# Residual rows of the last two token blocks: storing them to DRAM after the mixer and reloading them for the final combine

A Trainium2 kernel in Tile, reviewed for correctness before it was run.

## The reference

~~~python
import jax, jax.numpy as jnp
from jax import lax
import numpy as np
D_MODEL = 1024
BATCH = 1
SEQ = 1024
DEPTH = 1
DEC_BATCH = 8
DEC_SEQ = 4
PAST_LEN = 2048
PAGE_SIZE = 128
HEAD_DIM = 64
ATTN_DIM = D_MODEL // 2
N_Q_HEADS = ATTN_DIM // HEAD_DIM
N_KV_HEADS = N_Q_HEADS // 4
KV_DIM = N_KV_HEADS * HEAD_DIM
CONV_DIM = D_MODEL - ATTN_DIM
CONV_GROUPS = CONV_DIM // HEAD_DIM
CONV_WIDTH = 3
WINDOW = 128
ROPE_THETA = 10000.0
IN_PROJ_DIM = ATTN_DIM + 2 * KV_DIM + 3 * CONV_DIM
N_EXPERT_GROUPS = 4
EXPERTS_PER_GROUP = 8
N_EXPERTS = N_EXPERT_GROUPS * EXPERTS_PER_GROUP
TOP_K_IN_GROUP = 2
EXPERT_HIDDEN = D_MODEL // 2
MOE_BLOCK = 128
RMS_EPS = 1e-5
kernel_name = "hybrid_swa_sink_shortconv_hmoe_step"
def _rmsnorm(x, gain):
    xf = x.astype(jnp.float32)
    xf = xf * lax.rsqrt(jnp.mean(xf * xf, axis=-1, keepdims=True) + RMS_EPS)
    return (xf * gain.astype(jnp.float32)).astype(x.dtype)
def _group_rmsnorm(x, gain, n_groups):
    shp = x.shape
    xg = x.astype(jnp.float32).reshape(shp[:-1] + (n_groups, shp[-1] // n_groups))
    xg = xg * lax.rsqrt(jnp.mean(xg * xg, axis=-1, keepdims=True) + RMS_EPS)
    return (xg.reshape(shp) * gain.astype(jnp.float32)).astype(x.dtype)
def _adaln(c, w_mod, b_mod):
    m = jax.nn.silu(c) @ w_mod + b_mod
    return jnp.split(m[:, None, :], 6, axis=-1)
def _modulated_norm(x, gain, shift, scale):
    return _rmsnorm(x, gain) * (1 + scale) + shift
def _rope(x, pos):
    half = HEAD_DIM // 2
    inv_freq = ROPE_THETA ** (-jnp.arange(half, dtype=jnp.float32) / half)
    ang = pos.astype(jnp.float32)[:, None] * inv_freq[None, :]
    cos = jnp.cos(ang)[None, :, None, :]
    sin = jnp.sin(ang)[None, :, None, :]
    xf = x.astype(jnp.float32)
    x1, x2 = xf[..., :half], xf[..., half:]
    return jnp.concatenate([x1 * cos - x2 * sin, x2 * cos + x1 * sin], axis=-1).astype(x.dtype)
def _mixer_inputs(h, w_in, pos):
    n, s, _ = h.shape
    splits = [ATTN_DIM, ATTN_DIM + KV_DIM, ATTN_DIM + 2 * KV_DIM,
              ATTN_DIM + 2 * KV_DIM + CONV_DIM, ATTN_DIM + 2 * KV_DIM + 2 * CONV_DIM]
    q, k, v, h_conv, gate_b, gate_c = jnp.split(h @ w_in, splits, axis=-1)
    q = _rope(q.reshape(n, s, N_Q_HEADS, HEAD_DIM), pos)
    k = _rope(k.reshape(n, s, N_KV_HEADS, HEAD_DIM), pos)
    v = v.reshape(n, s, N_KV_HEADS, HEAD_DIM)
    return q, k, v, gate_c * h_conv, gate_b
def _sink_attention(q, k, v, q_pos, k_pos, sinks):
    n, nb, nq, _, _ = q.shape
    g = N_Q_HEADS // N_KV_HEADS
    qg = q.reshape(n, nb, nq, N_KV_HEADS, g, HEAD_DIM)
    s = jnp.einsum("nbqkgd,nbskd->nbkgqs", qg, k).astype(jnp.float32) * (HEAD_DIM ** -0.5)
    qp = q_pos[:, :, None]
    kp = k_pos[:, None, :]
    valid = (kp <= qp) & (qp - kp < WINDOW) & (kp >= 0)
    s = jnp.where(valid[None, :, None, None], s, -jnp.inf)
    sink = sinks.astype(jnp.float32).reshape(N_KV_HEADS, g)[None, None, :, :, None, None]
    m = jnp.maximum(jnp.max(s, axis=-1, keepdims=True), sink)
    p = jnp.exp(s - m)
    p = p / (jnp.sum(p, axis=-1, keepdims=True) + jnp.exp(sink - m))
    o = jnp.einsum("nbkgqs,nbskd->nbqkgd", p.astype(v.dtype), v)
    return o.reshape(n, nb * nq, N_Q_HEADS * HEAD_DIM)
def _band_attention(q, k, v, sinks):
    n, s = q.shape[:2]
    nb = s // WINDOW
    qb = q.reshape(n, nb, WINDOW, N_Q_HEADS, HEAD_DIM)
    def band(t):
        tb = t.reshape(n, nb, WINDOW, N_KV_HEADS, HEAD_DIM)
        prev = jnp.concatenate([jnp.zeros_like(tb[:, :1]), tb[:, :-1]], axis=1)
        return jnp.concatenate([prev, tb], axis=2)
    q_pos = jnp.arange(s, dtype=jnp.int32).reshape(nb, WINDOW)
    k_pos = jnp.concatenate([q_pos - WINDOW, q_pos], axis=1)
    return _sink_attention(qb, band(k), band(v), q_pos, k_pos, sinks)
def _depthwise_conv(u_ext, conv_w):
    return lax.conv_general_dilated(
        u_ext, conv_w[:, None, :].astype(u_ext.dtype), window_strides=(1,), padding="VALID",
        dimension_numbers=("NWC", "WIO", "NWC"), feature_group_count=CONV_DIM)
def _hier_moe(h, w_group, b_group, w_expert, b_expert, w_gate, w_up, w_down):
    shp = h.shape
    x = h.reshape(-1, D_MODEL)
    m = x.shape[0]
    lg = (x @ w_group + b_group).astype(jnp.float32)
    pg = jax.nn.softmax(lg, axis=-1)
    grp = jnp.argmax(lg, axis=-1).astype(jnp.int32)
    pg_sel = jnp.take_along_axis(pg, grp[:, None], axis=-1)
    le = (x @ w_expert + b_expert).astype(jnp.float32).reshape(m, N_EXPERT_GROUPS, EXPERTS_PER_GROUP)
    le = jnp.take_along_axis(le, grp[:, None, None], axis=1)[:, 0]
    top_v, top_i = lax.top_k(le, TOP_K_IN_GROUP)
    gate = pg_sel * jax.nn.softmax(top_v, axis=-1)
    expert = grp[:, None] * EXPERTS_PER_GROUP + top_i.astype(jnp.int32)
    a = m * TOP_K_IN_GROUP
    flat_e = expert.reshape(-1)
    order = jnp.argsort(flat_e)
    sorted_e = flat_e[order]
    counts = jnp.bincount(flat_e, length=N_EXPERTS)
    start = jnp.cumsum(counts) - counts
    padded = (counts + MOE_BLOCK - 1) // MOE_BLOCK * MOE_BLOCK
    pend = jnp.cumsum(padded)
    pstart = pend - padded
    dest = pstart[sorted_e] + jnp.arange(a, dtype=jnp.int32) - start[sorted_e]
    n_blocks = -(-(a + N_EXPERTS * (MOE_BLOCK - 1)) // MOE_BLOCK)
    p_rows = n_blocks * MOE_BLOCK
    tok_buf = jnp.full((p_rows,), m, jnp.int32).at[dest].set((order // TOP_K_IN_GROUP).astype(jnp.int32))
    w_buf = jnp.zeros((p_rows,), jnp.float32).at[dest].set(gate.reshape(-1)[order])
    block_e = jnp.minimum(
        jnp.searchsorted(pend, jnp.arange(n_blocks, dtype=jnp.int32) * MOE_BLOCK, side="right"),
        N_EXPERTS - 1)
    x_pad = jnp.concatenate([x, jnp.zeros((1, D_MODEL), x.dtype)], axis=0)
    xb = x_pad[tok_buf].reshape(n_blocks, MOE_BLOCK, D_MODEL)
    def expert_block(args):
        xblk, e = args
        return (jax.nn.silu(xblk @ w_gate[e]) * (xblk @ w_up[e])) @ w_down[e]
    yb = lax.map(expert_block, (xb, block_e))
    y = jnp.zeros((m + 1, D_MODEL), jnp.float32).at[tok_buf].add(
        yb.reshape(p_rows, D_MODEL).astype(jnp.float32) * w_buf[:, None])
    return y[:m].astype(h.dtype).reshape(shp)
def _layer(x, c, pos, k_past, v_past, u_past, p):
    (attn_norm, ffn_norm, w_mod, b_mod, w_in, conv_w, sinks, gn_attn, gn_conv, w_out,
     w_group, b_group, w_expert, b_expert, w_gate, w_up, w_down) = p
    shift_a, scale_a, gate_a, shift_f, scale_f, gate_f = _adaln(c, w_mod, b_mod)
    h = _modulated_norm(x, attn_norm, shift_a, scale_a)
    q, k, v, u, gate_b = _mixer_inputs(h, w_in, pos)
    if k_past is None:
        attn_o = _band_attention(q, k, v, sinks)
        k_all, v_all = k, v
        u_all = jnp.pad(u, ((0, 0), (CONV_WIDTH - 1, 0), (0, 0)))
        keep = min(WINDOW, x.shape[1])
    else:
        keep = k_past.shape[1]
        k_all = jnp.concatenate([k_past, k], axis=1)
        v_all = jnp.concatenate([v_past, v], axis=1)
        k_pos = jnp.concatenate([pos[0] - keep + jnp.arange(keep, dtype=jnp.int32), pos])
        attn_o = _sink_attention(q[:, None], k_all[:, None], v_all[:, None], pos[None], k_pos[None], sinks)
        u_all = jnp.concatenate([u_past, u], axis=1)
    conv_o = gate_b * _depthwise_conv(u_all, conv_w)
    mix = jnp.concatenate([_group_rmsnorm(attn_o, gn_attn, N_Q_HEADS),
                           _group_rmsnorm(conv_o, gn_conv, CONV_GROUPS)], axis=-1) @ w_out
    x = x + gate_a * mix
    h = _modulated_norm(x, ffn_norm, shift_f, scale_f)
    x = x + gate_f * _hier_moe(h, w_group, b_group, w_expert, b_expert, w_gate, w_up, w_down)
    return x, k_all[:, -keep:], v_all[:, -keep:], u_all[:, -(CONV_WIDTH - 1):]
def setup_inputs(seed: int = 0) -> dict:
    key = jax.random.key(seed)
    ks = jax.random.split(key, 25)
    f32 = jnp.float32
    keep = min(WINDOW, PAST_LEN)
    d_in = D_MODEL ** -0.5
    def nrm(k, shape, s):
        return jax.random.normal(k, shape, f32) * s
    return {
        "x_prompt": nrm(ks[0], (BATCH, SEQ, D_MODEL), 1.0),
        "x_sample": nrm(ks[1], (DEC_BATCH, DEC_SEQ, D_MODEL), 1.0),
        "cache_k": nrm(ks[2], (DEPTH, DEC_BATCH, keep, N_KV_HEADS, HEAD_DIM), 1.0),
        "cache_v": nrm(ks[3], (DEPTH, DEC_BATCH, keep, N_KV_HEADS, HEAD_DIM), 1.0),
        "state_conv": nrm(ks[4], (DEPTH, DEC_BATCH, CONV_WIDTH - 1, CONV_DIM), 1.0),
        "c_prompt": nrm(ks[5], (BATCH, D_MODEL), 1.0),
        "c_sample": nrm(ks[6], (DEC_BATCH, D_MODEL), 1.0),
        "attn_norm": 1.0 + nrm(ks[7], (DEPTH, D_MODEL), 0.1),
        "ffn_norm": 1.0 + nrm(ks[8], (DEPTH, D_MODEL), 0.1),
        "w_mod": nrm(ks[9], (DEPTH, D_MODEL, 6 * D_MODEL), 0.5 * d_in),
        "b_mod": nrm(ks[10], (DEPTH, 6 * D_MODEL), 0.02),
        "w_in": nrm(ks[11], (DEPTH, D_MODEL, IN_PROJ_DIM), d_in),
        "conv_w": nrm(ks[12], (DEPTH, CONV_WIDTH, CONV_DIM), CONV_WIDTH ** -0.5),
        "attn_sinks": nrm(ks[13], (DEPTH, N_Q_HEADS), 1.0),
        "out_norm_attn": 1.0 + nrm(ks[14], (DEPTH, ATTN_DIM), 0.1),
        "out_norm_conv": 1.0 + nrm(ks[15], (DEPTH, CONV_DIM), 0.1),
        "w_out": nrm(ks[16], (DEPTH, D_MODEL, D_MODEL), d_in),
        "w_group": nrm(ks[17], (DEPTH, D_MODEL, N_EXPERT_GROUPS), d_in),
        "b_group": nrm(ks[18], (DEPTH, N_EXPERT_GROUPS), 0.01),
        "w_expert": nrm(ks[19], (DEPTH, D_MODEL, N_EXPERTS), d_in),
        "b_expert": nrm(ks[20], (DEPTH, N_EXPERTS), 0.01),
        "w_gate": nrm(ks[21], (DEPTH, N_EXPERTS, D_MODEL, EXPERT_HIDDEN), d_in),
        "w_up": nrm(ks[22], (DEPTH, N_EXPERTS, D_MODEL, EXPERT_HIDDEN), d_in),
        "w_down": nrm(ks[23], (DEPTH, N_EXPERTS, EXPERT_HIDDEN, D_MODEL), EXPERT_HIDDEN ** -0.5),
        "final_norm": 1.0 + nrm(ks[24], (D_MODEL,), 0.1),
    }
def reference(x_prompt, x_sample, cache_k, cache_v, state_conv, c_prompt, c_sample,
              attn_norm, ffn_norm, w_mod, b_mod, w_in, conv_w, attn_sinks,
              out_norm_attn, out_norm_conv, w_out, w_group, b_group, w_expert, b_expert,
              w_gate, w_up, w_down, final_norm):
    pos_p = jnp.arange(x_prompt.shape[1], dtype=jnp.int32)
    pos_s = PAST_LEN + jnp.arange(x_sample.shape[1], dtype=jnp.int32)
    xp, xs = x_prompt, x_sample
    kp_l, vp_l, up_l, ks_l, vs_l, us_l = [], [], [], [], [], []
    for l in range(DEPTH):
        p = (attn_norm[l], ffn_norm[l], w_mod[l], b_mod[l], w_in[l], conv_w[l], attn_sinks[l],
             out_norm_attn[l], out_norm_conv[l], w_out[l], w_group[l], b_group[l],
             w_expert[l], b_expert[l], w_gate[l], w_up[l], w_down[l])
        xp, kp, vp, up = _layer(xp, c_prompt, pos_p, None, None, None, p)
        xs, k_s, v_s, u_s = _layer(xs, c_sample, pos_s, cache_k[l], cache_v[l], state_conv[l], p)
        kp_l.append(kp)
        vp_l.append(vp)
        up_l.append(up)
        ks_l.append(k_s)
        vs_l.append(v_s)
        us_l.append(u_s)
    y_prompt = _rmsnorm(xp, final_norm)
    y_sample = _rmsnorm(xs, final_norm)
    return (y_prompt, y_sample, jnp.stack(kp_l), jnp.stack(vp_l), jnp.stack(up_l),
            jnp.stack(ks_l), jnp.stack(vs_l), jnp.stack(us_l))
_drawn_inputs = setup_inputs
def setup_inputs(seed=0):
    import zlib
    import numpy as np
    out = dict(_drawn_inputs(seed))
    spreads = {}
    factors = {'attn_sinks': 8.0, 'b_group': 25.54, 'b_expert': 24.888, 'out_norm_attn': 2.772}
    for name, (base, spread) in spreads.items():
        noise = np.random.default_rng([zlib.crc32(name.encode()), seed]).standard_normal(out[name].shape)
        drawn = base * np.exp(spread * noise) if base else spread * noise
        out[name] = __import__('jax').numpy.asarray(drawn.astype(out[name].dtype))
    for name, factor in factors.items():
        out[name] = (out[name] * factor).astype(out[name].dtype)
    return out
~~~

## The kernel before

This version deadlocked:

~~~text
DeadlockException: Deadlock detected!
Tile xgh_5270 (needed by I-5333, InstTensorTensor from kernel.py::1400) is waiting for a slot of tag 'x1' of pool 'x1p' (bufs=2); all of that tag's slots are held by x1_4929, x1_5049.
If the tiles on a line above must be live at the same time, raise bufs= for their tag or give some of them another tag.
  line 1623, in kernel: with _tile.TileContext(nc) as tc:
~~~

Parts that the change does not touch are left out, as marked.

~~~python
from contextlib import ExitStack
import numpy as np
import concourse.bass as bass
import concourse.tile as tile
from concourse import mybir
from concourse._compat import with_exitstack
F32 = mybir.dt.float32
F32R = mybir.dt.float32r
BF16 = mybir.dt.bfloat16
F16 = mybir.dt.float16
I32 = mybir.dt.int32
AF = mybir.ActivationFunctionType
OP = mybir.AluOpType
AX = mybir.AxisListType
D = 1024
KC = D // 128
NP_ = 1024
NS = 32
NT = NP_ + NS
NB = 9
THIRD = NT // 3
EPS = 1e-5
NE = 32
HID = 512
RATE = 1.9
SD = 2
HVY = 64
NHS = 32
H0 = 2
AP = (0, 3, 6)
LAG = 1
W0 = 65
WS, WE, W2, WQ, WN = 1, 8, 1, 1, 2
BIG = 1.0e30
NOTOK = 4096
_PIECES = [("ident", 128), ("cos", 9 * 32), ("sin", 9 * 32), ("pmask", 256), ("sm1", 8), ("sm2", 128),
           ("sm3", 32), ("tri", 128), ("rev", 32), ("vtab", 1), ("jtab", 9), ("q4", 1), ("q2", 1), ("t128", 9), ("bo", 2 * 4), ("iota", 288), ("sel9", 9)]
_AT = {}
_NC = 0
# ... lines 40 to 77 left out
def tile_kernel(ctx, tc, A, outs, dbg=None, stop=None):
    nc = tc.nc
    PE, ACT, DVE, POOL, SP = nc.tensor, nc.scalar, nc.vector, nc.gpsimd, nc.sync
    ctx.enter_context(tc.manual_schedule())
    y_p, y_s, nk_p, nv_p, ncv_p, nk_s, nv_s, ncv_s = outs
    per = ctx.enter_context(tc.tile_pool(name="per", bufs=1))
    sm = ctx.enter_context(tc.tile_pool(name="sm", bufs=2))
    dram = ctx.enter_context(tc.tile_pool(name="dram", bufs=1, space=bass.MemoryType.DRAM))
    ps = ctx.enter_context(tc.tile_pool(name="ps", bufs=1, space=bass.MemoryType.PSUM))
    def bank(tag, bufs):
        return ps.tile([128, 512], F32, tag=tag, name=tag, bufs=bufs)
# ... lines 89 to 94 left out
    NCL = _AT["iota"][0]
    con = per.tile([128, NCL], F32, name="con")
# ... lines 97 to 105 left out
    neghalf = per.tile([128, 8], F32, name="neghalf")
    POOL.memset(neghalf, -0.5)
    modbuf = dram.tile([9, 6 * D], F32, name="modbuf")
    h2buf = dram.tile([NT, D], F32, name="h2buf")
    x1buf = dram.tile([NT, D], F32, name="x1buf")
    ybuf = dram.tile([2 * NT, D], F32, name="ybuf")
# ... lines 112 to 115 left out
    def xrows(b):
        return xp[b * 128:(b + 1) * 128, :] if b < 8 else xs
    def toks(b):
        return slice(128 * b, 128 * b + pb(b))
    def third(th):
        return slice(th * THIRD, (th + 1) * THIRD)
    def rstd(ss, n, w, scale, eng=None):
        r = sm.tile([128, 8], F32, name="rstd", bufs=10)
        t = sm.tile([128, 8], F32, name="rs_t", bufs=4)
# ... lines 125 to 137 left out
    ET = mybir.EngineType
    NRAW = 4
    rawp = ctx.enter_context(tc.tile_pool(name="rawp", bufs=NRAW))
# ... lines 141 to 143 left out
    def issue():
        if queue:
# ... lines 146 to 150 left out
            r = rawp.tile([128, 1024], F32, tag="raw", name="raw")
# ... lines 152 to 155 left out
    mM = ctx.enter_context(tc.tile_pool(name="mM", bufs=1))
    M = mM.tile([128, KC, NT], F32, tag="M", name="M")
    p1 = ctx.enter_context(ExitStack())
    mp = p1.enter_context(tc.tile_pool(name="mp", bufs=1))
    st = mp.tile([128, NT], F32, name="st")
    Asc = mp.tile([128, KC, 9], F32, name="Asc")
    Ssh = mp.tile([128, KC, 9], F32, name="Ssh")
    par = mp.tile([128, 28], F32, name="par")
    scT = mp.tile([128, KC, 32], F32, name="scT")
    sink = mp.tile([128, 8], F32, name="sink")
    sinks = mp.tile([128, 2], F32, name="sinks")
    stT = mp.tile([128, 4, 8, 2], F32, name="stT")
    POOL.memset(scT, 0.0)
    sp = ctx.enter_context(tc.tile_pool(name="sp", bufs=1))
    hp = ctx.enter_context(ExitStack())
    hpool = hp.enter_context(tc.tile_pool(name="hpool", bufs=1))
    kTz = [hpool.tile([128, NT], F32, name=f"kTz{g}") for g in range(2)]
    v_all = hpool.tile([128, NB, 128], F32, name="v_all")
# ... lines 174 to 177 left out
    crow = sp.tile([9, D], F32, tag="cc", name="crow")
# ... lines 179 to 184 left out
    tmp = t0.enter_context(tc.tile_pool(name="tmp", bufs=1))
    prow = tmp.tile([28, 128], F32, tag="tcs", name="prow")
# ... lines 187 to 189 left out
    qst = t0.enter_context(tc.tile_pool(name="qst", bufs=1))
    EARLY = (2, 0, 3, 1)
    wqs = [sp.tile([128, 2112], F32R, tag="s", name="wqs", bufs=2) for _ in range(2)]
    wm_h, wm_l = (hpool.tile([128, KC, 512], F32, tag=t_, name="wm_" + t_) for t_ in ("hTh", "hTl"))
    wm_q = [qst.tile([128, 4, 512], F32, tag=t_, name="wm_" + t_) for t_ in ("Wqh1", "Wql")]
# ... lines 195 to 199 left out
    sel = tmp.tile([128, 9], F32, name="sel")
# ... lines 201 to 210 left out
    strow = tmp.tile([16, 512], F32, tag="qk", name="strow")
# ... lines 212 to 249 left out
    xs_t = sp.tile([32, D], F32, tag="cc", name="xs_t")
    def xv(b):
        return M[:, :, toks(b)] if b < 8 else xs_t.rearrange("t (k d) -> t k d", d=128)
    RS = {}
    def x_stat(b):
        n = pb(b)
        sq = tmp.tile([128, KC, 128], BF16, tag="qr", name="xsq")
        ss = sm.tile([128, 1], F32, name="ss", bufs=4)
# ... lines 258 to 261 left out
    def x_turn(b):
# ... lines 263 to 266 left out
        for h in range(2):
            (ACT.copy if h else DVE.tensor_copy)(M[:, 4 * h:4 * h + 4, toks(b)],
                                                 ts[h].rearrange("p (k n) -> p k n", n=128)[:, :, :n])
    MP = {}
    def mod_mm(n, w, done=None):
# ... lines 272 to 280 left out
        else:
            row = tmp.tile([9, 512], F32, name="bmod")
            SP.dma_start(row, bass.AP(tensor=bm_ap.tensor, offset=bm_ap.offset + n * 512, ap=[[0, 9], [1, 512]]))
        part = tmp.tile([128, 512], F32, tag="mpart", name="mpart")
# ... lines 285 to 306 left out
    Wqh = [qst.tile([128, 4, 768], F32R, tag=f"Wqh{h}", name=f"Wqh{h}") for h in range(2)]
    Wql = qst.tile([128, 2048], F32R, tag="Wql", name="Wql")
# ... lines 309 to 325 left out
    def hblock(b, halves=(0, 1)):
        n = pb(b)
        c = slice(4 * halves[0], 4 * halves[-1] + 4)
        kc = 4 * len(halves)
        m = M[:, c, toks(b)]
        if b < 8:
            a, s = Asc[:, c, 0:1].to_broadcast([128, kc, n]), Ssh[:, c, 0:1].to_broadcast([128, kc, n])
            DVE.tensor_tensor(m, m, a, op=OP.mult)
            DVE.tensor_tensor(m, m, s, op=OP.add)
        else:
# ... lines 336 to 338 left out
            DVE.tensor_tensor(m4, m4, s, op=OP.add)
        split(m, hTh[:, c, toks(b)], hTl[:, c, toks(b)])
    QO = {}
    def qkv_part(b, lo, hi):
# ... lines 343 to 346 left out
        for k in range(lo, hi):
            sh, sl = hTh[:, k, toks(b)], hTl[:, k, toks(b)]
            for part, o in enumerate((oq[:n], ok[:n, :256])):
                passes(o, sh, sl, wq("h", k, part), wq("l", k, part), k == 0, k == KC - 1)
# ... lines 351 to 366 left out
    hTh = hpool.tile([128, KC, NT], F32R, tag="hTh", name="hTh")
    hTl = hpool.tile([128, KC, NT], F32R, tag="hTl", name="hTl")
# ... lines 369 to 395 left out
    def qkv(b):
# ... lines 397 to 399 left out
        qk = tmp.tile([128, 640], F32, name="qk")
# ... lines 401 to 404 left out
    def rope(b, qk):
        n = pb(b)
        tcs = tmp.tile([128, 640], F32, name="tcs")
        qr = tmp.tile([128, 640], F32, tag="qr", name="qr")
# ... lines 409 to 422 left out
    def qk_turn(b, qr):
# ... lines 424 to 428 left out
        PE.transpose(t2_[:, 0:n], qr[:n, 512:640], ident[:n, :n])
        ACT.copy(M[:, 0:4, toks(b)], t.rearrange("p (k n) -> p k n", n=128)[:, :, :n])
        for g in range(2):
            ACT.copy(kTz[g][64 * g:64 * g + 64, toks(b)], t2_[64 * g:64 * g + 64, 0:n])
        if b == 7:
            POOL.dma_start(nk_p[0, 0].rearrange("s g d -> s (g d)"), qr[:, 512:640])
# ... lines 435 to 442 left out
    def conv_head():
        r = take(("wc", 0)).rearrange("p (k n) -> p k n", n=128)
        cw = sp.tile([128, 2, 4, 128], F32R, tag="cc", name="cw")
# ... lines 446 to 481 left out
    def w_slot():
        i = ws["n"]
        ws["n"] += 1
        t = sp.tile([128, 2, 1024], F32R, tag="s", name="wf", bufs=2) if i < 2 else ws["wpa"][:, i - 2]
# ... lines 486 to 495 left out
    def mix_split(b, half):
        n = pb(b)
        mixes["n"] += 1
        if mixes["n"] % 5 == 1:
            t = sp.tile([128, 8, 128], F32R, tag="cc", name="mf")
            mh, ml = t[:, 0:4], t[:, 4:8]
        else:
            mh, ml = (fp.tile([128, 4, 128], F32R, name=z, bufs=4) for z in ("mh", "ml"))
        split(M[:, 4 * half:4 * half + 4, toks(b)], mh[:, :, :n], ml[:, :, :n])
        MX[b, half] = mh, ml
    t1 = ctx.enter_context(ExitStack())
    at = t1.enter_context(tc.tile_pool(name="at", bufs=1))
    ncv = at.tile([128, 4, 18], F32, name="ncv")
    kvt = {}
    for nm, o_ in (("cache_k", nk_s), ("cache_v", nv_s)):
        r = sp.tile([128, 8, 128], F32, tag="s" if nm == "cache_k" else "cc", name=nm, bufs=2 if nm == "cache_k" else 1)
# ... lines 512 to 514 left out
    WC = {}
    def conv_split(i):
        r = take(("wc", i)).rearrange("p (k n) -> p k n", n=128) if i else conv_r
        WC[i] = [] if i else [None, None]
        for k2 in range(0 if i else 2, 4):
            wh = at.tile([128, 2, 128], F32R, name="wch", bufs=8)
            wl = at.tile([128, 2, 128], F32R, name="wcl", bufs=8)
# ... lines 522 to 524 left out
    def conv_gen():
        U = CV = HS = None
# ... lines 527 to 543 left out
    def conv_out(i, ct, j, th, o):
        s = third(th)
        if j == 0:
            if th == 0:
                cb["h"] = at.tile([128, NT], F32, name="hs")
            ACT.copy(cb["h"][:, s], o[:, :THIRD])
        elif j == 1:
            HS = cb["h"]
            if th == 0:
                cb["u"] = at.tile([128, 1026 + 48], F32, name="u")
            U = cb["u"]
# ... lines 555 to 566 left out
            CV = cb["cv"] = at.tile([128, NT], F32, name="cv")
# ... lines 568 to 575 left out
    def norm_rstd(b, half):
        n = pb(b)
        t = tp()
        PE.transpose(t[:n, 0:128], st[:, toks(b)], ident)
        return rstd(t[:n, 0:128].rearrange("p (i j) -> p i j", j=32)[:, :, 2 * half:2 * half + 2], n, 8, 1.0, DVE)
    def norm_rows(b, rs, pool):
        n = pb(b)
        rx = pool.tile([128, 8, 64], F32, tag="pt" if pool is at else "rx", name="rx", bufs=4 if pool is at else 2)
        ACT.copy(rx[:n], rs[:n, :, None].to_broadcast([n, 8, 64]))
        return rx
    def norm_apply(b, half, rx):
        n = pb(b)
        t = tp()
        for c in range(4):
            PE.transpose(t[:, c * 128:c * 128 + n], rx[:n, 2 * c:2 * c + 2].rearrange("p a d -> p (a d)"), ident[:n, :n])
        m = M[:, 4 * half:4 * half + 4, toks(b)]
        DVE.tensor_tensor(m, m, t.rearrange("p (k n) -> p k n", n=128)[:, :, :n], op=OP.mult)
    pmask = C("pmask")
    def soft_max(s, snk, w):
        mx = sm.tile([128, 8], F32, name="mx")
        es = sm.tile([128, 8], F32, name="es")
# ... lines 597 to 601 left out
    def soft_exp(z):
        s, mx, es, w = z
        den = sm.tile([128, 8], F32, name="den")
# ... lines 605 to 614 left out
    S_ = {}
    def scores(b):
# ... lines 617 to 619 left out
        s = S_[b] = sp.tile([128, 8, 256], F32, tag="s", name="s", bufs=2)
        for hh in range(4):
            o = sc()
            for g in range(2):
                PE.matmul(o[:, g * 256:g * 256 + nk], M[:, hh, toks(b)], kTz[g][:, k0:k0 + nk], start=True, stop=True)
            DVE.scalar_tensor_tensor(s[:, hh:8:4, :nk], o.rearrange("p (g k) -> p g k", g=2)[:, :, :nk], 0.125,
                                     mk[:, None, :].to_broadcast([128, 2, nk]), op0=OP.mult, op1=OP.add)
            yield
        return soft_max(s[:, :, :nk], sink, 8)
    def values(b):
# ... lines 630 to 632 left out
        for g in range(2):
            for c in range(len(blocks)):
# ... lines 635 to 637 left out
                pts[g, c] = at.tile([128, 512], F32, tag="pt", name="pt", bufs=4)
# ... lines 639 to 641 left out
        for c, kb in enumerate(blocks):
            for g in range(2):
                PE.matmul(o[64 * g:64 * g + 64], v_all[:, kb, g * 64:(g + 1) * 64], pts[g, c],
                          start=c == 0, stop=c == len(blocks) - 1)
        ACT.copy(M[:, 0:4, toks(b)], o.rearrange("p (k n) -> p k n", n=128))
        yield
    def sample_keys():
        kc = at.tile([128, 1024], F32, tag="cv", name="kc")
# ... lines 650 to 656 left out
    def sample_scores():
        kc = kvt["kc"]
        s = S_["s"] = sp.tile([128, 2, NT], F32, tag="s", name="s", bufs=2)
        for g in range(2):
            qz = at.tile([128, 4, 32], F32, name="qz")
# ... lines 662 to 676 left out
    def sample_values():
# ... lines 678 to 681 left out
        for n in range(10):
            if n < 9:
# ... lines 684 to 687 left out
                pt = at.tile([128, 512], F32, tag="pt", name="pt", bufs=4)
# ... lines 689 to 699 left out
    SQ = {}
    def stat_sq(c, th):
        sq = SQ[c, th] = at.tile([128, THIRD], F32, name="sq", bufs=3)
# ... lines 703 to 754 left out
    def conv_state():
        t1_tail = at.tile([18, 512], F32, tag="pt", name="nrow", bufs=4)
# ... lines 757 to 762 left out
    ONW = {W0: lambda: wo_split(0), W0 + 2: lambda: wo_split(1), 70: lambda: mix_split(0, 0)}
# ... lines 764 to 793 left out
    wpa = ctx.enter_context(tc.tile_pool(name="wpa", bufs=1))
    ws["wpa"] = wpa.tile([128, 6, 2, 1024], F32R, tag="wa", name="wa")
    x1p = ctx.enter_context(tc.tile_pool(name="x1p", bufs=1))
    fp = t2.enter_context(tc.tile_pool(name="fp", bufs=1))
    xr = {}
    def load_xr(b):
        xr[b] = fp.tile([128, D], F32, name="xr", bufs=2)
        SP.dma_start(xr[b][:pb(b)], xrows(b))
    w_g, w_u, w_d = A["w_gate"][0], A["w_up"][0], A["w_down"][0]
    GT, DT = {}, {}
# ... lines 804 to 810 left out
    def issue2():
        DT[1].append(rawp.tile([128, 1024], F32, tag="raw", name="raw")[:, None, :])
# ... lines 813 to 817 left out
    def wide(t):
        return t.rearrange("p (g k n) -> p g k n", g=2, n=512)
    def drows(z):
        return [t[:, i] for t in DT[z] for i in range(4 // len(DT[z]))]
    def bc_row(dst, src, off, n=128):
# ... lines 823 to 825 left out
    OUT = {}
# ... lines 827 to 839 left out
    gate_a = fp.tile([128, D], F32, name="gate_a")
    a_f = fp.tile([128, D], F32, name="a_f")
    b_f = fp.tile([128, D], F32, name="b_f")
    ffn = fp.tile([128, D], F32, tag="ffn", name="ffn")
    wr = fp.tile([128, KC, 36], F32, name="wr")
    br = fp.tile([128, 36], F32, name="br")
# ... lines 846 to 873 left out
    out_half(1, 0, stats1)
    wo_split(7)
    bc_row(b_f, modbuf, 3 * D)
    SP.dma_start(wr[:, :, 0:4], A["w_group"][0].rearrange("(k p) n -> p k n", p=128))
    SP.dma_start(wr[:, :, 4:36], A["w_expert"][0].rearrange("(k p) n -> p k n", p=128))
    for nm, a, w in (("b_group", 0, 4), ("b_expert", 4, 32)):
        z = A[nm]
        SP.dma_start(br[:, a:a + w], bass.AP(tensor=z.tensor, offset=z.offset, ap=[[0, 128], [1, w]]))
    room_ = con[:, _AT["cos"][0]:_AT["cos"][0] + 1000]
    iota = room_[:, 384:672]
    vf = room_[:, 672:960].rearrange("p (j e) -> p j e", e=32)
    row1 = room_[:, 960:961]
    SP.dma_start(iota, A["consts"][:, NCL:NCL + 288])
    iota_h = room_[:, 192:336].bitcast(F16)
    POOL.tensor_copy(iota_h, iota)
    POOL.tensor_copy(row1, C("vtab")[:, 0:1])
    POOL.memset(vf, float(NOTOK))
    tri = per.tile([128, 128], BF16, name="tri")
    ones = per.tile([128, 128], BF16, name="ones")
    gates = per.tile([128, NB, 2], F32, name="gates")
    cum = per.tile([128, 32], BF16, name="cum")
    cumn = per.tile([128, 32], F32, name="cumn")
    POOL.memset(ones, 1.0)
    POOL.memset(cumn, 0.0)
    POOL.memset(cum, 0.0)
    rev = C("rev")
    POOL.tensor_copy(tri, C("tri"))
    rows_s = {}
    def sample_rows(step):
        if step == 0:
            for i, off in ((1, 4 * D), (2, 3 * D)):
                rows_s[i] = fp.tile([32, D], F32, name=f"row_s{i}")
                seq_rows(rows_s[i], off)
        else:
            DVE.scalar_tensor_tensor(rows_s[1], rows_s[1], 1.0, ffn[:32], op0=OP.add, op1=OP.mult)
            rows_s[0] = fp.tile([32, D], F32, tag="ffn", name="row_s0")
            seq_rows(rows_s[0], 2 * D)
    one_, cb, bT = C("tri")[0:1], room_[:, 336:372], room_[:, 372:372 + KC]
    POOL.memset(one_, 1.0)
    SP.dma_start(bT, bass.AP(tensor=modbuf.tensor, offset=modbuf.offset + 3 * D, ap=[[1, 128], [128, KC]]))
    def bias_row(step):
        o = tp()
        if step == 0:
            for k in range(KC):
                PE.matmul(o[0:1, 0:36], bT[:, k:k + 1], wr[:, k], start=k == 0, stop=k == KC - 1)
            DVE.tensor_tensor(cb[0:1], o[0:1, 0:36], br[0:1], op=OP.add)
        else:
            PE.matmul(o[:, 0:36], one_, cb[0:1], start=True, stop=True)
            ACT.copy(cb, o[:, 0:36])
    H2, X1 = {}, {}
    ORD = [0, 1, 2, 3, 4, 5, 6, 8, 7]
    def finish0(b):
        n = pb(b)
        x1 = X1[b] = x1p.tile([128, D], F32, name="x1", bufs=2)
        o = OUT.pop(b)
        for h in range(2):
            s = slice(h * 512, (h + 1) * 512)
            if b < 8:
                ACT.copy(x1[:n, s], o[h][:n])
            else:
                DVE.tensor_tensor(x1[:n, s], o[h][:n], rows_s[0][:n, s], op=OP.mult)
        return x1
    def finish(b, x1):
        n = pb(b)
        x = xr.pop(b)
        if b < 8:
            DVE.tensor_tensor(x1[:n], x1[:n], gate_a[:n], op=OP.mult)
        DVE.tensor_tensor(x1[:n], x1[:n], x[:n], op=OP.add)
        if b < 7:
            SP.dma_start(x1buf[toks(b)], x1[:n])
        ss = sm.tile([128, 1], F32, name="ss", bufs=4)
        ACT.activation(x[:n], x1[:n], AF.Square, accum_out=ss[:n])
        return x1, rstd(ss[:n], n, 1, 1.0 / D)
    def finish2(b, x1, r):
        n = pb(b)
        h2 = fp.tile([128, D], F32, name="h2", bufs=2)
        DVE.scalar_tensor_tensor(h2[:n], x1[:n], r[:n, 0:1], (a_f if b < 8 else rows_s[1])[:n], op0=OP.mult, op1=OP.mult)
        yield
        DVE.tensor_tensor(h2[:n], h2[:n], (b_f if b < 8 else rows_s[2])[:n], op=OP.add)
        (SP if b < 7 else ACT).dma_start(h2buf[toks(b)], h2[:n])
        H2[b] = h2
    LG = {}
    def router(b):
        n = pb(b)
        h2 = H2.pop(b)
        hT = fp.tile([128, KC, 128], F32, tag="h2T", name="h2T", bufs=1)
        ts = [sc(), sc()]
        for h in range(2):
            for k in range(4):
                PE.transpose(ts[h][:, k * 128:k * 128 + n], h2[:n, (4 * h + k) * 128:(4 * h + k + 1) * 128], ident[:n, :n])
            ACT.copy(hT[:, 4 * h:4 * h + 4, :n], ts[h].rearrange("p (k n) -> p k n", n=128)[:, :, :n])
        return hT
    def logits(b, hT):
        n = pb(b)
        o = tp()
        for k in range(KC):
            PE.matmul(o[:n, 0:36], hT[:, k, :n], wr[:, k], start=k == 0, stop=k == KC - 1)
        return o
    def add_bias(b, o):
        n = pb(b)
        LG[b] = sm.tile([128, 36], F32, name="L", bufs=2)
        if n < 128:
            DVE.memset(LG[b], 0.0)
        DVE.tensor_tensor(LG[b][:n], o[:n, 0:36], br[:n], op=OP.add)
    RT, RW = {}, {}
    turn = {"n": 0}
    def choose(b):
        ix, oh, ohs = (sm.tile([128, *z], dt, name=n_, bufs=3)
                       for z, dt, n_ in (((2,), F32, "rix"), ((2, 32), F32, "roh"), ((32,), BF16, "ohs")))
        RT[b] = ix, oh, ohs
        w = RW[b] = sm.tile([128, 6], F32, name="rw", bufs=4)
        L = LG.pop(b)
        t4 = sm.tile([128, 4], F32, name="rt4", bufs=2)
        turn["n"] ^= 64
        lem, tt = (room_[:, z + turn["n"]:z + 32 + turn["n"]] for z in (0, 32))
        lg, le = L[:, 0:4], L[:, 4:36]
        mx, gi, m1, m2, d, se = (w[:, j:j + 1] for j in range(6))
        r4, r32 = rev[:, 28:32], rev
        DVE.tensor_reduce(mx, lg, axis=AX.X, op=OP.max)
        yield
        DVE.scalar_tensor_tensor(t4, lg, mx, r4, op0=OP.is_equal, op1=OP.mult)
        yield
        DVE.tensor_reduce(gi, t4, axis=AX.X, op=OP.max)
        yield
        DVE.tensor_scalar(t4, r4, gi, None, op0=OP.not_equal)
        DVE.tensor_scalar(mx, mx, -1.0, None, op0=OP.mult)
        ex = sm.tile([128, 4], F32, name="rex", bufs=1)
        ACT.activation(ex, lg, AF.Exp, bias=mx, accum_out=se)
        yield
        DVE.scalar_tensor_tensor(lem.rearrange("p (g e) -> p g e", e=8), t4[:, :, None].to_broadcast([128, 4, 8]),
                                 -BIG, le.rearrange("p (g e) -> p g e", e=8), op0=OP.mult, op1=OP.add)
        yield
        for j, m_ in enumerate((m1, m2)):
            DVE.tensor_reduce(m_, lem, axis=AX.X, op=OP.max)
            yield
            DVE.scalar_tensor_tensor(tt, lem, m_, r32, op0=OP.is_equal, op1=OP.mult)
            yield
            DVE.tensor_reduce(ix[:, j:j + 1], tt, axis=AX.X, op=OP.max)
# ... lines 1012 to 1044 left out
    def place(*bs):
# ... lines 1046 to 1055 left out
        pos, q, je = (sm.tile([128, 3, 2], F32, name=n_, bufs=1)[:, :k] for n_ in ("rpos", "rq", "rje"))
        q8 = sm.tile([128, 3, 2, 8], F32, name="rq8", bufs=1)[:, :k]
# ... lines 1058 to 1078 left out
    def list_part(units, eng, mm):
        for r, c_, b, j in units:
            n = pb(b)
            at_, at1 = (fp.tile([128, 128], BF16, name=n_, bufs=2)[:n] for n_ in ("rA1", "rA2"))
            col = fp.tile([128, 288], BF16, name="rB", bufs=2)[:n]
# ... lines 1084 to 1095 left out
    B = lambda p: ORD[p]
    for p in range(NB - 2):
        b = B(p)
        load_xr(B(p + 1))
        mix_split(B(p + 2), 0)
        norm_apply(B(p + 1), 1, rxs.pop(B(p + 1)))
        out_half(b, 1)
        mm = []
        if p > 1:
            (units, _), = weave(place(B(p - 2)))
            run(list_part(units, POOL, mm))
        mix_split(B(p + 1), 1)
        if p == 0:
            DVE.scalar_tensor_tensor(a_f, a_f, 1.0, ffn, op0=OP.add, op1=OP.mult)
        x1 = finish0(b)
        if p:
            hT = router(B(p - 1))
        fin1 = finish(b, x1)
        if p + 3 < NB:
            rss[B(p + 3)] = norm_rstd(B(p + 3), 1)
        rxs[B(p + 2)] = norm_rows(B(p + 2), rss.pop(B(p + 2)), fp)
        def filler(c):
            if p and c == 2:
                add_bias(B(p - 1), logits(B(p - 1), hT))
        out_half(B(p + 2), 0, filler)
        if mm:
            list_mm(mm, True, True)
        if p:
            weave(choose(B(p - 1)))
        weave(finish2(b, *fin1))
        if p > 1:
            list_add()
            weights(B(p - 2))
        if p in (1, 3):
            sample_rows(p // 2)
        if p in (3, 5):
            bias_row(p // 4)
    DT[0] = [sp.tile([128, 2, 1024], F32, tag="s", name="dts", bufs=2) for _ in range(2)]
    load_d(0, 0)
    def part(g, n):
        for _ in range(n):
            next(g)
            yield
    def chain(*gs):
        for g in gs:
            yield from g
    def last_rows(b):
        x1, x, o = x1p.tile([128, D], F32, name="x1", bufs=2), xr.pop(b), OUT.pop(b)
        X1[b] = x1
        xa = fp.tile([128, D], F32, tag="h2", name="xa", bufs=2)
        hT = fp.tile([128, KC, 128], F32, tag="h2T", name="h2T", bufs=1)
        ss = sm.tile([128, 2], F32, name="ss2", bufs=1)
        for h in range(2):
            s = slice(h * 512, (h + 1) * 512)
            DVE.tensor_tensor(x1[:, s], o[h], gate_a[:, s], op=OP.mult)
            DVE.tensor_tensor(x1[:, s], x1[:, s], x[:, s], op=OP.add)
            yield
            ACT.activation(x[:, s], x1[:, s], AF.Square, accum_out=ss[:, h:h + 1])
            DVE.tensor_tensor(xa[:, s], x1[:, s], a_f[:, s], op=OP.mult)
            t = sc()
            for k in range(4):
                PE.transpose(t[:, k * 128:(k + 1) * 128], xa[:, (4 * h + k) * 128:(4 * h + k + 1) * 128], ident)
            ACT.copy(hT[:, 4 * h:4 * h + 4], t.rearrange("p (k n) -> p k n", n=128))
            yield
        POOL.tensor_tensor(ss[:, 0:1], ss[:, 0:1], ss[:, 1:2], op=OP.add)
        return logits(b, hT), xa, rstd(ss[:, 0:1], 128, 1, 1.0 / D)
    def last_h2(b, o, xa, r):
        LG[b] = sm.tile([128, 36], F32, name="L", bufs=2)
        DVE.scalar_tensor_tensor(xa, xa, r[:, 0:1], b_f, op0=OP.mult, op1=OP.add)
        ACT.dma_start(h2buf[toks(b)], xa)
        yield
        DVE.scalar_tensor_tensor(LG[b], o[:, 0:36], r[:, 0:1], cb, op0=OP.mult, op1=OP.add)
    b5, b6, b7, b8 = ORD[5:]
    load_xr(b8)
    norm_apply(b8, 1, rxs.pop(b8))
    out_half(b7, 1)
    mm = []
    (units, _), = weave(place(b5))
    mix_split(b8, 1)
    mrow = mM.tile([128, 8448], F32, tag="M", name="rawM")
    GT[2], sg = wide(mrow[:, 0:8192]), mrow[:, 8192:8448]
    load_gu(2, 2)
    x1 = finish0(b7)
    hT = router(b6)
    fin = finish(b7, x1)
    out_half(b8, 1, lambda c: add_bias(b6, logits(b6, hT)) if c == 1 else None)
    waf = wpa.tile([128, 12288], F32, tag="wa", name="gta")
    GT[0], DT[2] = wide(waf[:, 0:8192]), [waf[:, 8192:].rearrange("p (k n) -> p k n", k=4)]
    load_gu(0, 0)
    load_d(2, 2)
    def tail():
        yield from list_part(units, DVE, mm)
        yield from finish2(b7, *fin)
        list_mm(mm, True, False, acc)
        o = logits(b7, router(b7))
        fin8 = yield from last_rows(b8)
        return o, fin8
    selr = mp.tile([128, 1024], F32, tag="st", name="sel")
    sel, gm2, gm4 = selr[:, 0:256].rearrange("p (i n) -> p i n", i=2), selr[:, 256:768], selr[:, 768:1024]
    for i, (g, a) in enumerate(((4, 0), (2, 0))):
        POOL.tensor_copy(sel[:, i].rearrange("p (q t) -> p q t", q=g), ident[:, None, a:a + 128 // g].to_broadcast([128, g, 128 // g]))
    _, (o, fin8) = weave(choose(b6), tail())
    add_bias(b7, o)
    weave(choose(b7), chain(last_h2(b8, *fin8), choose(b8)))
    (units, rt), = weave(place(b6, b7, b8))
    cntp = tp()
    for i, b in enumerate((b6, b7, b8)):
        PE.matmul(cntp[:, 0:32], ones[:pb(b)], rt[i][2][:pb(b)], start=i == 0, stop=False)
    PE.matmul(cntp[:, 0:32], ones, cum, start=False, stop=True)
    cnt = sm.tile([128, 32], F32, name="cnt", bufs=1)
    ACT.copy(cnt, cntp[:, 0:32])
    for u, _ in enumerate(list_part(units, DVE, mm)):
        list_mm(mm, False, u == len(units) - 1)
    o = lm.pop("o")
    DVE.tensor_tensor(vf[:, 0], vf[:, 0], o[:, 0:32], op=OP.add)
    if dbg and "h2" in dbg:
        POOL.dma_start(dbg["h2"], h2buf)
        POOL.dma_start(dbg["x1"], x1buf)
    t2.close()
    if stop == "phase1":
        return
    xp2 = ctx.enter_context(tc.tile_pool(name="xp2", bufs=1))
    e2 = ctx.enter_context(ExitStack())
    ep = e2.enter_context(tc.tile_pool(name="ep", bufs=1))
    GT[1] = wide(ep.tile([128, 8192], F32, name="gte"))
    load_gu(1, 1)
    def quarters(z):
        return [GT[z][:, g, 2 * i:2 * i + 2].rearrange("p k n -> p (k n)") for g in range(2) for i in range(4)]
    six, gix = (xp2.tile([128, 2, 32], I32, name=n_) for n_ in ("six", "gix"))
    isp, iss = (xp2.tile([128, 2, 32], F32, name=n_) for n_ in ("isp", "iss"))
    isph, issh = (xp2.tile([128, NHS], F32, name=n_) for n_ in ("isph", "issh"))
    sixh, gixh = (xp2.tile([128, NHS], I32, name=n_) for n_ in ("sixh", "gixh"))
    lrow_i = xp2.tile([1, NE], I32, name="lrow_i")
    hrow_i = xp2.tile([1, 2 * (NHS + 1)], I32, name="hrow_i")
    cf = xp2.tile([1, H0 + NHS, 2], I32, name="cf")
    sl = xp2.tile([128, 6], F32, name="sl")
    xg = ep.tile([128, 512], F32, name="xg")
    ys = ep.tile([128, 512], F32, name="ys")
    hT = ep.tile([128, 256], F32, name="hT")
    cc = sp.tile([128, 1024], F32, tag="cc", name="cc")
    xT, sgh = cc[:, 0:512], cc[:, 512:1024]
    xgh, yh = (x1p.tile([128, D], F32, tag="x1", name=n_, bufs=2) for n_ in ("xgh", "yh"))
    gm1 = ep.tile([128, D], F32, name="gm1")
    xTh = [ep.tile([128, KC, 128], F32R, name=n_) for n_ in ("xTh", "xTl")]
    cv = [ep.tile([128, 2, 512], F32R, name=f"cv{i}") for i in range(4)]
# ... lines 1241 to 1251 left out
    ORDER = [2, 0, 1] + list(range(3, NE))
# ... lines 1253 to 1267 left out
    SURE = "a count of comparisons"
    LE = (ET.PE, ET.Activation, ET.DVE, ET.Pool)
# ... lines 1270 to 1348 left out
    def d_piece(n):
        conv(n % 3, drows(2)[n // 2][:, 512 * (n % 2):512 * (n % 2) + 512])
    def h_prep():
        for h, X in enumerate((Xh, Hh)):
# ... lines 1353 to 1357 left out
    def h_gu():
        for k in range(KC):
            xh, xl = (z[:, k] for z in xTh)
            cs = [cv[(2 * k + g) % 4] for g in range(2)]
            P = Ph0, Ph1
# ... lines 1363 to 1453 left out
    LF, HF = {}, {}
    NEXT = {}
# ... lines 1456 to 1464 left out
        return p if p < 3 else (p - 3) % 2
    def heavy_flag(s):
        n = NHS + 1
        HF[s] = value(hrow_i[0:1, n + s + 1:n + s + 2], (ET.SP,), 1)
    def heavy_load(s, fn):
        with tc.If(HF[s] > 0):
            fn(2, nc.values_load(hrow_i[0:1, s + 1:s + 2], engines=(ET.SP,), min_val=0, max_val=NE - 1))
    l_gather(0)
    for (a, b), z in (((0, 2), slice(1, 3)), ((3, NE), slice(3, NE))):
        DVE.tensor_tensor(cf[:, z, 0], nz[:, a:b], lt[:, a:b], op=OP.mult)
    DVE.tensor_copy(lrow_i, lt)
    for i, g in enumerate((4, 2)):
        index_rest(g, six[:, i], isp[:, i], iss[:, i], *at4[i])
    DVE.tensor_tensor(vf[:, 1:], vf[:, 1:], o[:, 32:288].rearrange("p (j e) -> p j e", e=32), op=OP.add)
    hl = h_list()
    run(hl, 1)
    now = l_prep(0)
    l_gather(1)
    run(hl, 2)
    for b in (b5, b6, b7, b8):
        weights(b)
    for i in range(H0 + NHS):
        (c, f), s, p = now, i - H0, ORDER[i] if i < NE else None
        z = slot_of(p) if i < NE else None
        if i < NE and follower(p) is not None:
            LF[follower(p)] = value(lrow_i[0:1, follower(p):follower(p) + 1], (ET.SP,), 1)
        if s >= 0:
            with tc.If(f > 0):
                h_gu()
            heavy_flag(s)
            heavy_load(s, load_gu)
        if i < NE:
            sized(c, lambda G: gate_up(GT[z], G))
            ring_load(p, load_gu)
        if i == 0:
            run(hl)
            h_gather(H0)
            heavy_flag(-1)
            heavy_load(-1, load_gu)
            heavy_load(-1, load_d)
        if s >= 0:
            with tc.If(f > 0):
                h_turn()
        if i < NE:
            turn(Hl, sg, 2)
            DVE.tensor_copy(hT, Hl[:, 0:256])
        now = l_prep(i + 1) if i + 1 < H0 + NHS else (None, None)
        l_gather(i + 2)
        if s >= 0:
            with tc.If(f > 0):
                h_down(s)
            heavy_load(s, load_d)
        if p == 30:
            X1.update(enumerate(quarters(1)[0:7]))
            gate_s = quarters(1)[7]
            for b in range(7):
                SP.dma_start(X1[b], x1buf[toks(b)])
            seq_rows(gate_s[:32], 5 * D)
        if now[1] is not None:
            with tc.If(now[1] > 0):
                h_prep()
            h_gather(i + 2)
        if i < NE:
            sized(c, lambda G: down(drows(z), G, p))
            ring_load(p, load_d)
        if p == 30:
            fn_row = drows(1)[3]
            bc_row(fn_row, A["final_norm"], 0)
    Y4 = quarters(2) + quarters(0) + drows(2)
    Y = [Y4[2 * b:2 * b + 2] for b in range(NB)]
    y_rows = y_p[0]
    ys_rows = y_s.rearrange("n s d -> (n s) d")
    order = [8, 7, 0, 1, 2, 3, 4, 5, 6]
    slot = {b: i for i, b in enumerate(order)}
    def x1_of(b):
        return X1[b][:pb(b)]
    for b in order:
        for j in range(2):
            SP.dma_start(Y[slot[b]][j][:pb(b)], ybuf[NT * j + 128 * b:NT * j + 128 * b + pb(b)])
    halves = [slice(512 * h, 512 * h + 512) for h in range(2)]
    DG = {b: drows(1)[i // 4][:, 256 * (i % 4):256 * (i % 4) + 256].rearrange("p (j n) -> p j n", j=2)
          for i, b in enumerate(b for b in order if slot[b] not in AP)}
    for b, dg in DG.items():
        n = pb(b)
        for j in range(2):
            ACT.activation(dg[:n, j, :n], ident[:n, :n], AF.Copy, scale=gates[:n, b, j:j + 1])
    def weigh(b):
        n = pb(b)
        y = [z[:n] for z in Y[slot[b]]]
        if b not in DG:
            ACT.activation(y[0], y[0], AF.Copy, scale=gates[:n, b, 0:1])
            return y[0]
        o = [acc(), acc()]
        for h in range(2):
            for j in range(2):
                PE.matmul(o[h][:n], DG[b][:n, j, :n], y[j][:, halves[h]], start=j == 0, stop=j == 1)
        return o
    def combine(b, o):
        n = pb(b)
        x1 = x1_of(b)
        y = [z[:n] for z in Y[slot[b]]]
        if b in DG:
            for s in halves:
                DVE.tensor_tensor(x1[:, s], x1[:, s], o.pop(0)[:n], op=OP.add)
            return
        DVE.scalar_tensor_tensor(o, y[1], gates[:n, b, 1:2], o, op0=OP.mult, op1=OP.add)
        if b == 8:
            DVE.tensor_tensor(o, o, gate_s[:n], op=OP.mult)
        POOL.tensor_tensor(x1, x1, o, op=OP.add)
    def last_norm(b):
        n = pb(b)
        ss = sm.tile([128, 1], F32, name="ss", bufs=4)
        ACT.activation(Y[slot[b]][1][:n], x1_of(b), AF.Square, accum_out=ss[:n])
        return rstd(ss[:n], n, 1, 1.0 / D)
    def put_out(b, r):
        n = pb(b)
        out = Y[slot[b]][0][:n]
        DVE.scalar_tensor_tensor(out, x1_of(b), r[:n, 0:1], fn_row[:n], op0=OP.mult, op1=OP.mult)
        SP.dma_start(y_rows[toks(b)] if b < 8 else ys_rows, out)
    last = []
    o = weigh(order[0])
    for i, b in enumerate(order):
        nx = order[i + 1] if i + 1 < NB else None
        o2 = weigh(nx) if nx in DG else None
        combine(b, o)
        if nx is not None and nx not in DG:
            o2 = weigh(nx)
        if len(last) > LAG:
            put_out(*last.pop(0))
        last.append((b, last_norm(b)))
        o = o2
    for z in last:
        put_out(*z)
    e2.close()
_INS = ['x_prompt', 'x_sample', 'cache_k', 'cache_v', 'state_conv', 'c_prompt', 'c_sample', 'attn_norm', 'ffn_norm',
        'w_mod', 'b_mod', 'w_in', 'conv_w', 'attn_sinks', 'out_norm_attn', 'out_norm_conv', 'w_out', 'w_group',
        'b_group', 'w_expert', 'b_expert', 'w_gate', 'w_up', 'w_down', 'final_norm']
_OUTS = [((1, 1024, 1024), 'float32'), ((8, 4, 1024), 'float32'), ((1, 1, 128, 2, 64), 'float32'),
         ((1, 1, 128, 2, 64), 'float32'), ((1, 1, 2, 512), 'float32'), ((1, 8, 128, 2, 64), 'float32'),
         ((1, 8, 128, 2, 64), 'float32'), ((1, 8, 2, 512), 'float32')]
def kernel(**inputs):
# ... lines 1606 to 1612 left out
    for name in _INS:
        a = _np.ascontiguousarray(inputs[name])
        arrays[f"in_{name}_dram"] = a
        ins[name] = nc.dram_tensor(f"in_{name}_dram", a.shape, _mybir.dt.from_np(a.dtype), kind="ExternalInput").ap()
    c = shape_constants()
    arrays["in_consts_dram"] = c
    ins["consts"] = nc.dram_tensor("in_consts_dram", c.shape, _mybir.dt.from_np(c.dtype), kind="ExternalInput").ap()
    for i, (shape, dtype) in enumerate(_OUTS):
        dt = _mybir.dt.from_np(_np.dtype(dtype))
        outs.append(nc.dram_tensor(f"out_{i}_dram", shape, dt, kind="ExternalOutput").ap())
# ... lines 1623 to 1627 left out
~~~

## The change

The residual rows x1 of blocks 7 and 8 used to stay in the two `x1` slots of pool `x1p` until the final combine, while the heavy-expert tiles `xgh` and `yh` need those same slots. The change sends both blocks through `x1buf`, as blocks 0 to 6 already go. `finish` now stores every block it handles, and `last_h2` stores the last one. The rows come back into expert-weight space that is free by then: `drows(1)[2]` for block 7 and `drows(2)[3]` for block 8.

~~~diff
--- before.py
+++ after.py
@@ -938,10 +938,9 @@
         x = xr.pop(b)
         if b < 8:
             DVE.tensor_tensor(x1[:n], x1[:n], gate_a[:n], op=OP.mult)
         DVE.tensor_tensor(x1[:n], x1[:n], x[:n], op=OP.add)
-        if b < 7:
-            SP.dma_start(x1buf[toks(b)], x1[:n])
+        SP.dma_start(x1buf[toks(b)], x1[:n])
         ss = sm.tile([128, 1], F32, name="ss", bufs=4)
         ACT.activation(x[:n], x1[:n], AF.Square, accum_out=ss[:n])
         return x1, rstd(ss[:n], n, 1, 1.0 / D)
     def finish2(b, x1, r):
@@ -1162,8 +1161,9 @@
     def last_h2(b, o, xa, r):
         LG[b] = sm.tile([128, 36], F32, name="L", bufs=2)
         DVE.scalar_tensor_tensor(xa, xa, r[:, 0:1], b_f, op0=OP.mult, op1=OP.add)
         ACT.dma_start(h2buf[toks(b)], xa)
+        ACT.dma_start(x1buf[toks(b)], X1[b])
         yield
         DVE.scalar_tensor_tensor(LG[b], o[:, 0:36], r[:, 0:1], cb, op0=OP.mult, op1=OP.add)
     b5, b6, b7, b8 = ORD[5:]
     load_xr(b8)
@@ -1529,8 +1529,12 @@
             ring_load(p, load_d)
         if p == 30:
             fn_row = drows(1)[3]
             bc_row(fn_row, A["final_norm"], 0)
+            X1[7] = drows(1)[2]
+            SP.dma_start(X1[7], x1buf[toks(7)])
+    X1[8] = drows(2)[3]
+    SP.dma_start(X1[8][:pb(8)], x1buf[toks(8)])
     Y4 = quarters(2) + quarters(0) + drows(2)
     Y = [Y4[2 * b:2 * b + 2] for b in range(NB)]
     y_rows = y_p[0]
     ys_rows = y_s.rearrange("n s d -> (n s) d")
~~~

## The check

The check is the build for the chip, then a run in the instruction-level simulator with its race detector on. The run must end, and the outputs must be finite and agree with the reference within bounds. The ways it can end:

A. it passes
B. a data race: two accesses to the same memory (SBUF, PSUM or DRAM) that nothing orders, a PSUM bank conflict among them
C. a semaphore race: a wait that different increments can meet, or an increment or clear that is not ordered with a wait and can change what the wait sees
D. deadlock or hang: instructions wait on each other for ever, whether the build finds the cycle, the simulator stops, or the run times out
E. NaN or inf turns up in an output or on the way
F. wrong values: finite, but they differ from the reference by more than the check allows
G. a read of memory that was never written or still holds another tile's data, or an access out of bounds
H. the build refuses the kernel: no space, an operand or instruction that the hardware rules do not allow, or a check of the builder such as low-precision accumulation
I. the chip stops the program with an error

## The review, before the run

**Which block takes which path.** `ORD` ends in 5, 6, 8, 7, so `b7` is block 8 (32 rows) and `b8` is block 7 (128 rows). `finish(b7, x1)` skipped its store under `b < 7` and now writes `x1buf[1024:1056]`. Block 7 goes through `last_rows` and `last_h2`, and the new ACT store writes `x1buf[896:1024]`. With the seven older stores, all 1056 rows are written exactly once.

**Slots of tag `x1` (bufs=2), the riskiest place.** The holders were the block 8 tile from `finish0` and the block 7 tile from `last_rows`. Both lived until `x1_of` in the combine.
- Block 8's last accessors are now the SP store, the ACT `Square` and the multiply in `finish2`.
- Block 7's last accessors are the DVE and ACT work in `last_rows` and the ACT store in `last_h2`.
- All of these precede the first write of `xgh`, and none waits on anything later. The ACT store needs DVE results from `last_rows`. DVE waits for that store only at `xgh` or `yh`, so there is no cycle.
- `xgh` and `yh` then need two slots and two are free.
- No other visible reader keeps the old tiles: `X1[7]` and `X1[8]` are rebound before `x1_of` reads them.

**Is the value final when stored?** In `finish` the store follows the residual add, and `finish2` only reads x1. In `last_rows` both halves are added before `last_h2` runs. The round trip is fp32, so it is exact.

**`X1[7] = drows(1)[2]`.** `DT[1]` holds four raw tiles of 1024 columns.
- `fn_row` takes row 3. `DG` has six entries at `i // 4`, so it takes rows 0 and 1. Row 2 is free.
- Expert 30 uses slot (30-3)%2 = 1 and expert 31 uses slot 0. Expert 30 has no follower in slot 1.
- The load is traced after `down(drows(z), G, p)` of p=30, so the write-after-read is tracked as it is for `fn_row`. Heavy experts load only into slot 2.

**`X1[8] = drows(2)[3]`.** `Y4` has 8 + 8 + 4 = 20 pieces and `Y` uses 18, up to `drows(2)[1]`. Rows 2 and 3 are free. The load stands after the loop, so every conditional `heavy_load(s, load_d)` and every read by `d_piece` comes before it in program order.

**DRAM ordering.** `x1buf` is a Tile DRAM tile, so the ACT or SP store orders the later SP read through a completion semaphore. The DMA page of the Trainium skill says a shared queue does not order a dependent DMA. That is no problem here, because the wait is generated from the tracked dependency. `h2buf` already uses an ACT store with a later read.

**Semaphores.** No hand-written increment or wait is added. The new SP and ACT DMAs are unconditional, outside every `tc.If`.

**Shapes and uninitialised reads.** `X1[7]` is [128, 1024] against 128 DRAM rows. `X1[8][:pb(8)]` is 32 rows, and `x1_of` slices to the same 32. Block 7 sits in `Y` slot 1 and is combined on DVE from PSUM. Block 8 sits in slot 0 and is combined on POOL from SBUF only.

**SP queue.** The block 8 store makes SP wait for DVE before it issues `load_gu(0, 0)`. The loads that DVE needs, `xr` and `rows_s[0]` among them, were issued by SP earlier, so this costs time but does not block.

**Space.** No new tile or pool is added, and the earlier build had already opened `xp2` and `ep` before it stopped.

**Least trust.** The heavy path using `xgh` and `yh` in recycled `x1` slots deserves the least trust. The previous build's scheduling stopped at the first write of `xgh`, so neither the schedule nor a run beyond that point has been confirmed. Its gather and index code is not shown. A gather that skips rows would leave bytes of the old x1 tile visible. Another tag could also be short of slots later on. Nothing shown points to either.

Chances: A 73%, B 4%, C 2%, D 8%, E 1%, F 4%, G 5%, H 2%, I 1%.

Forecast: A.

## The result

The version passed the check. It also gave the right result on a Trainium2 chip.

## Why

**The slots of tag `x1`, where the earlier build stopped.** That message names `xgh` as the waiter, with both slots of tag 'x1' (bufs=2) held by two tiles named x1.
- In code order the last two writers of that tag before `xgh` are `finish0(b7)` for block 8 and then `last_rows(b8)` for block 7. That these are the two holders is read from the order of the code.
- The first write of `xgh` is an InstTensorTensor at line 1400, in the helpers left out.
- The old tiles were still read after the expert loop, through `x1_of` in `combine` and `last_norm`. So `xgh` stood earlier in code order but needed slots whose last readers stood later.

The change ends both lives before the expert loop. Block 8's tile ends with the store in `finish`, the `Square` and `finish2`. Block 7's ends with `ACT.dma_start(x1buf[toks(b)], X1[b])`. `X1[7]` and `X1[8]` are then bound to other memory before `combine`. The two versions differ only in these lines, and the second one builds and passes, so the long lives were the cause. Moving only one block would have left one slot held while `xgh` and `yh` need two (not run).

**The rows in DRAM.** `finish` handles blocks 0 to 6 and block 8, and `last_h2` handles block 7, so all 1056 rows of `x1buf` are written. Both stores follow the residual add. The loads name the same tile `x1buf`, so Tile orders them behind the stores. Keeping `if b < 7:` would have made the load of block 8 read rows never written (not run).

**The home of block 7.** `X1[7] = drows(1)[2]` lies in slot 1 of the down weights.
- The load stands after `down(drows(z), G, p)` for p == 30, and (30 - 3) % 2 = 1. The only later light expert, 31, falls to slot 0.
- `fn_row` takes row 3. `DG` has 9 - 3 = 6 entries, so `i // 4` reaches rows 0 and 1 only.
- Row 0 or 1 would have let `DG` overwrite the residual. Row 3 would have clashed with `fn_row` (neither run).

**The home of block 8.** `X1[8] = drows(2)[3]` lies in slot 2, which the heavy experts reload with `heavy_load(s, load_d)`.
- The loop runs to i = 33, s = 31. At p == 30, i is 30 and s is 28, so three heavy trips follow.
- A load of block 8 beside that of block 7 could have been overwritten by those trips when their flags are set, or have spoiled the weights they read. The load stands after the loop instead (the other order was not run).
- `Y` uses the first 18 of 20 pieces, ending at `drows(2)[1]`, so row 3 is free. Rows 0 or 1 would have met the expert outputs of the last block in `order` (not run).

**What stays open.** The body of the heavy path and `follower` are left out, so their own ordering rests on the pass and the reported chip run, not on code shown here. Nothing shown tells how many heavy trips the checked inputs took. The cost in time of the extra stores and loads is not shown.

## On a chip

The DMA page of the Trainium skill says that sharing a queue or engine does not order a DMA and a dependent DMA and that only the full completion increment does. Here the x1 rows go out on the SP and ACT queues and come back on SP, and the reported run on a Trainium2 chip gave the right result. How often it was run there is not shown.

## The review in hindsight

The forecast was right. The deciding step was to list the last accessors of both old x1 tiles, show that all of them precede the first write of `xgh`, and check that `X1[7]` and `X1[8]` are rebound before `x1_of`. The count of rows in `drows(1)`, `drows(2)`, `DG` and `Y` closed the question of the new homes.

One small statement went past the evidence. The review wrote that "DVE waits for that store only at `xgh`", but the tool message gives an InstTensorTensor without an engine, and the kernel issues such operations on POOL as well. The review also named a "gather that skips rows" as a risk in the recycled slots. The message showed that the instruction waiting for the `xgh` slot is a computation and not a DMA, but with the gather code left out that does not rule it out. Neither point bears on the result.

It said rightly that the load of block 8 stands after every heavy load, but it did not count the three heavy trips that remain after p == 30. That count is what makes the placement matter.

## What to carry to other kernels

When a slot deadlock names a waiter and its holders, find the last access, read or write, of each holder in code order; if it stands after the waiter, end that life earlier, for example by a store to DRAM and a reload into memory free by then. After such a move, check that every row reloaded was stored. Check too that each new home is past its last reader and its last conditional writer, trip by trip to the end of the loop, and that no other view of the same buffer covers it.
